# A change to a kernel

A Trainium2 kernel in Tile. Each change is traced through the code before it is run; then its result is given, and at the end why.

## The inputs

From the reference program:

~~~python
D_MODEL = 1024
BATCH = 1
SEQ = 512
DEPTH = 1
DEC_BATCH = 8
DEC_SEQ = 4
PAST_LEN = 4096
PAGE_SIZE = 128
N_META = 16
D_MIX = D_MODEL
D_MLSTM = D_MIX // 2
D_LRU = D_MIX - D_MLSTM
MLSTM_HEADS = 4
MLSTM_HEAD_DIM = D_MLSTM // MLSTM_HEADS
LRU_BLOCKS = 8
LRU_BLOCK_DIM = D_LRU // LRU_BLOCKS
CONV_WIDTH = 4
LRU_C = 8.0
CHUNK = 64
D_FF = ((8 * D_MODEL // 3 + 127) // 128) * 128
EPS = 1e-6
SPLITS = [D_MLSTM, 2 * D_MLSTM, 3 * D_MLSTM, 4 * D_MLSTM, 4 * D_MLSTM + MLSTM_HEADS,
          4 * D_MLSTM + 2 * MLSTM_HEADS, 4 * D_MLSTM + 2 * MLSTM_HEADS + D_LRU]
D_IN = 4 * D_MLSTM + 2 * MLSTM_HEADS + 2 * D_LRU
kernel_name = "hymba_mlstm_rglru_macaron_step"
~~~

The reference program's inputs, by name, type and shape:

~~~text
x_prompt: float32 [1, 512, 1024]
x_sample: float32 [8, 4, 1024]
state_mlstm_C: float32 [1, 8, 4, 128, 128]
state_mlstm_n: float32 [1, 8, 4, 128]
state_mlstm_m: float32 [1, 8, 4]
state_lru_h: float32 [1, 8, 512]
state_conv: float32 [1, 8, 3, 512]
meta_tokens: float32 [16, 1024]
g_ff1: float32 [1, 1024]
w_ff1_gate: float32 [1, 1024, 2816]
w_ff1_up: float32 [1, 1024, 2816]
w_ff1_down: float32 [1, 2816, 1024]
g_mix: float32 [1, 1024]
w_in: float32 [1, 1024, 3080]
b_gates: float32 [1, 8]
conv_w: float32 [1, 4, 512]
conv_b: float32 [1, 512]
w_rg_a: float32 [1, 8, 64, 64]
b_rg_a: float32 [1, 512]
w_rg_x: float32 [1, 8, 64, 64]
b_rg_x: float32 [1, 512]
lru_lambda: float32 [1, 512]
g_mlstm_out: float32 [1, 512]
g_lru_out: float32 [1, 512]
w_out: float32 [1, 1024, 1024]
g_ff2: float32 [1, 1024]
w_ff2_gate: float32 [1, 1024, 2816]
w_ff2_up: float32 [1, 1024, 2816]
w_ff2_down: float32 [1, 2816, 1024]
g_final: float32 [1024]
~~~

## The kernel

This version passes the check below.

~~~python
from contextlib import ExitStack
import concourse.bass as bass
import concourse.tile as tile
from concourse import mybir
from concourse._compat import with_exitstack
F32 = mybir.dt.float32
F32R = mybir.dt.float32r
AF = mybir.ActivationFunctionType
ALU = mybir.AluOpType
PSUM = bass.MemoryType.PSUM
P = 128
KD = 8
KF = 22
T = 560
C16 = 16
TQ = T - C16
NP = 528
NB = 8
H = 4
EPS = 1e-6
NEG = -1e30
G1, GM, G2, GF = 0, 8, 16, 24
CW = 32
CB = 48
BA = 52
BX = 56
LAM = 60
GH = 64
GL = 68
CS = 72
H0 = 168
N0 = 200
NCONST = 232
WO = (0, 512, 912, 1184, 1328, 1344)
WTOT = 1376
T0 = (16, 128, 256, 384, 512)
KROWS = (128, 128, 128, 128, 16, 32)
O_HP, O_HS, O_CP, O_CS, O_NP, O_NS = 0, 4, 36, 48, 144, 148
NOUT = 180
@with_exitstack
def hymba_step(ctx, tc, xT, wgu1, wdn1, win, wout, wgu2, wdn2, consts, small, c0t, wrg,
               y, o_small, o_m, o_cp, o_cs):
    nc = tc.nc
    act, dve, pool, pe = nc.scalar, nc.vector, nc.gpsimd, nc.tensor
    cst = ctx.enter_context(tc.tile_pool(name="cst", bufs=1))
    xsp = ctx.enter_context(tc.tile_pool(name="xsp", bufs=1))
    wp = ctx.enter_context(tc.tile_pool(name="wp", bufs=3))
    tp = ctx.enter_context(tc.tile_pool(name="tp", bufs=5))
    psm = ctx.enter_context(tc.tile_pool(name="psm", bufs=3, space=PSUM))
    psa = ctx.enter_context(tc.tile_pool(name="psa", bufs=2, space=PSUM))
    chunks = []
    def ff_chunks(wgu, wdn):
        for f in range(KF):
            chunks.append((wgu[f, 0], 1024))
            chunks.append((wgu[f, 1], 1024))
        for d in range(KD):
            for c, n in ((0, 1024), (1024, 1024), (2048, 768)):
                chunks.append((wdn[d, :, c:c + n], n))
    ff_chunks(wgu1, wdn1)
    for i in range(25):
        chunks.append((win[i], 1024))
    for d in range(KD):
        chunks.append((wout[d], 1024))
    ff_chunks(wgu2, wdn2)
    ready = {}
    state = {"emit": 0, "use": 0}
    AHEAD = 2
    def w_tiles(i):
        raw = wp.tile([P, 1024], F32, tag="raw", name="raw")
        hi = wp.tile([P, 1024], F32R, tag="hi", name="whi")
        lo = wp.tile([P, 1024], F32R, tag="lo", name="wlo")
        ready[i] = (hi, lo)
        return raw, hi, lo
    def w_part(i, t, c, n):
        raw, hi, lo = t
        nc.sync.dma_start(raw[:, c:c + n], chunks[i][0][:, c:c + n])
        act.copy(hi[:, c:c + n], raw[:, c:c + n])
        dve.tensor_tensor(lo[:, c:c + n], raw[:, c:c + n], hi[:, c:c + n], op=ALU.subtract)
    def prep_to(i):
        while state["emit"] <= min(i, len(chunks) - 1):
            j = state["emit"]
            w_part(j, w_tiles(j), 0, chunks[j][1])
            state["emit"] += 1
    def next_w():
        i = state["use"]
        state["use"] += 1
        prep_to(i + AHEAD)
        return ready.pop(i)
    def split_mm(ps, w, ks, xh, xl, c0, first, last, hfs=(0, 1), wk=None):
        wh, wl = w
        n = (T - c0) // 2
        for j, k in enumerate(ks):
            kk = k if wk is None else wk[j]
            ws = slice(kk * P, (kk + 1) * P)
            for i, (a, b) in enumerate(((wh, xh), (wh, xl), (wl, xh))):
                for hf in hfs:
                    pe.matmul(ps[:, hf, :n], a[:, ws], b[k][:, c0 + hf * n:c0 + hf * n + n],
                              start=first and j == 0 and i == 0,
                              stop=last and j == len(ks) - 1 and i == 2)
    def mm_tile(name="ps"):
        return psm.tile([P, 2, 512], F32, tag="mm", name=name)
    def aux_tile(name="aux"):
        return psa.tile([P, 512], F32, tag="aux", name=name)
    def halves(ap, n):
        return ap.rearrange("p (a b) -> p a b", a=2, b=n)
    X = cst.tile([P, KD, T], F32, name="X")
    C = cst.tile([P, NCONST], F32, name="C")
    sm = cst.tile([H, 10], F32, name="sm")
    eps_c = cst.tile([P, 1], F32, name="eps_c")
    pool.memset(eps_c, EPS)
    one_m = {}
    for n in (1024, 512, 128, 1):
        one_m[n] = cst.tile([P, P], F32, name=f"ones{n}")
        pool.memset(one_m[n], 1.0 / n)
    osm = cst.tile([P, NOUT], F32, name="osm")
    om = cst.tile([H, 9], F32, name="om")
    dum = cst.tile([P, 1], F32, name="dum")
    def new_xs():
        hi = [xsp.tile([P, T], F32R, tag=f"xh{k}", name=f"xh{k}") for k in range(KD)]
        lo = [xsp.tile([P, T], F32R, tag=f"xl{k}", name=f"xl{k}") for k in range(KD)]
        return hi, lo
    def newton(r, v, t, c=0.0):
        dve.scalar_tensor_tensor(t, v, c, r, op0=ALU.add, op1=ALU.mult)
        dve.scalar_tensor_tensor(t, t, -0.5, r, op0=ALU.mult, op1=ALU.mult)
        dve.scalar_tensor_tensor(r, t, 1.5, r, op0=ALU.add, op1=ALU.mult)
    def rsqrt(r, v, t):
        act.activation(r, v, AF.Abs_reciprocal_sqrt, bias=eps_c)
        newton(r, v, t, EPS)
    def tmp(name="tmp"):
        return tp.tile([P, T], F32, tag="t", name=name)
    class Norm:
        def __init__(self, gcol, c0):
            self.g, self.c0 = gcol, c0
            self.acc = cst.tile([P, T], F32, tag="acc", name="acc")
            self.r = cst.tile([P, T], F32, tag="r", name="r")
            self.hi = self.lo = None
        def split(self, d):
            c0 = self.c0
            if d == 0:
                self.hi, self.lo = new_xs()
            x = X[:, d, c0:]
            g = C[:, self.g + d:self.g + d + 1]
            act.activation(self.hi[d][:, c0:], x, AF.Identity, scale=g)
            dve.scalar_tensor_tensor(self.lo[d][:, c0:], x, g, self.hi[d][:, c0:].bitcast(F32),
                                     op0=ALU.mult, op1=ALU.subtract)
        def square(self, d):
            c0 = self.c0
            x = X[:, d, c0:]
            if d == 0:
                act.activation(self.acc[:, c0:], x, AF.Square)
            else:
                s = tmp("sq")
                act.activation(s[:, c0:], x, AF.Square)
                pool.tensor_tensor(self.acc[:, c0:], self.acc[:, c0:], s[:, c0:], op=ALU.add)
        def add(self, d):
            self.split(d)
            self.square(d)
        def finish(self):
            c0 = self.c0
            n = (T - c0) // 2
            t = tmp("rn")
            for hf in range(2):
                o = slice(c0 + hf * n, c0 + hf * n + n)
                ps = aux_tile("psn")
                pe.matmul(ps[:, :n], one_m[1024], self.acc[:, o], start=True, stop=True)
                rsqrt(self.r[:, o], ps[:, :n], t[:, o])
            return self.r
    def ffn_up(nrm, c0, hh, hl, f, pg, pu, r):
        n = (T - c0) // 2
        t, u = tmp("t"), tmp("u")
        tv, uv, rv = t[:, c0:], u[:, c0:], r[:, c0:]
        dve.tensor_tensor(halves(tv, n), pg[:, :, :n], halves(rv, n), op=ALU.mult)
        act.activation(tv, tv, AF.Silu)
        dve.tensor_tensor(halves(uv, n), pu[:, :, :n], halves(rv, n), op=ALU.mult)
        dve.tensor_tensor(uv, uv, tv, op=ALU.mult)
        act.copy(hh[f][:, c0:], uv)
        dve.tensor_tensor(hl[f][:, c0:], uv, hh[f][:, c0:], op=ALU.subtract)
    CK = [(0, 8), (8, 16), (16, 22)]
    def down_mm(ps, w3, hh, hl, c0, hfs=(0, 1), ck=CK):
        for c, (a, b) in enumerate(ck):
            w = next_w() if w3 is None else w3[c]
            split_mm(ps, w, range(a, b), hh, hl, c0, a == 0, b == KF, hfs, range(b - a))
    def h_tiles(hp):
        return ([hp.tile([P, T], F32R, name=f"hh{f}") for f in range(KF)],
                [hp.tile([P, T], F32R, name=f"hl{f}") for f in range(KF)])
    def resid(ps, d, c0, hfs=(0, 1)):
        n = (T - c0) // 2
        xv = halves(X[:, d, c0:], n)[:, hfs[0]:hfs[-1] + 1]
        dve.scalar_tensor_tensor(xv, ps[:, hfs[0]:hfs[-1] + 1, :n], 0.5, xv, op0=ALU.mult, op1=ALU.add)
    n1 = Norm(G1, 0)
    nc.sync.dma_start(C, consts)
    nc.sync.dma_start(X[:, 0, :], xT[0])
    act.activation(dum, eps_c, AF.Identity)
    wt = [w_tiles(i) for i in range(3)]
    state["emit"] = 3
    with tc.tile_pool(name="hp1", bufs=1) as hp:
        hh, hl = h_tiles(hp)
        p3 = [mm_tile("pg"), mm_tile("pu"), mm_tile("pg")]
        have_x, have_w, done = -1, [0, 0, 0], [0, 0, 0]
        for kind, j in (("w", 0), ("x", 0), ("x", 1), ("w", 1), ("x", 2), ("w", 2), ("x", 3), ("w", 0), ("x", 4),
                        ("w", 1), ("x", 5), ("w", 2), ("x", 6), ("x", 7)):
            if kind == "w":
                w_part(j, wt[j], have_w[j] * P, 512)
                have_w[j] += 4
            else:
                if j:
                    nc.sync.dma_start(X[:, j, :], xT[j])
                n1.split(j)
                n1.square(j)
                have_x = j
            if (kind, j) == ("x", 7):
                r = n1.finish()
            for i in range(3):
                ks = range(done[i], min(have_x + 1, have_w[i]))
                if ks:
                    split_mm(p3[i], ready[i], ks, n1.hi, n1.lo, 0, ks[0] == 0, ks[-1] == KD - 1)
                    done[i] = ks[-1] + 1
        nc.sync.dma_start(sm, small)
        for i in range(3):
            next_w()
        for f in range(KF):
            pg, pu = (p3[0], p3[1]) if f == 0 else (p3[2] if f == 1 else mm_tile("pg"), mm_tile("pu"))
            if f > 1:
                split_mm(pg, next_w(), range(KD), n1.hi, n1.lo, 0, True, True)
            if f > 0:
                split_mm(pu, next_w(), range(KD), n1.hi, n1.lo, 0, True, True)
            ffn_up(n1, 0, hh, hl, f, pg, pu, r)
        nm = Norm(GM, 0)
        for d in range(KD):
            ps = mm_tile("pd")
            down_mm(ps, None, hh, hl, 0)
            resid(ps, d, 0)
            nm.add(d)
    n2 = Norm(G2, C16)
    mixer(tc, dict(locals()))
    with tc.tile_pool(name="hp2", bufs=1) as hp:
        hh, hl = h_tiles(hp)
        r = None
        for f in range(KF):
            pg, pu = mm_tile("pg"), mm_tile("pu")
            split_mm(pg, next_w(), range(KD), n2.hi, n2.lo, C16, True, True)
            if r is None:
                r = n2.finish()
            split_mm(pu, next_w(), range(KD), n2.hi, n2.lo, C16, True, True)
            ffn_up(n2, C16, hh, hl, f, pg, pu, r)
        act.activation(dum, hl[KF - 1][:, C16:C16 + 1].bitcast(F32), AF.Abs_reciprocal_sqrt)
        acc = cst.tile([P, T], F32, tag="acc", name="acc")
        rf = cst.tile([P, T], F32, tag="r", name="rf")
        g = [C[:, GF + d:GF + d + 1] for d in range(KD)]
        def out_square(d, hf):
            x, o = X[:, d, C16 + 272 * hf:C16 + 272 * hf + 272], slice(272 * hf, 272 * hf + 272)
            if d == 0:
                act.activation(acc[:, o], x, AF.Square)
            else:
                s = tmp("sq")
                act.activation(s[:, :272], x, AF.Square)
                if d == KD - 1:
                    act.activation(x, x, AF.Identity, scale=g[d])
                    return s
                pool.tensor_tensor(acc[:, o], acc[:, o], s[:, :272], op=ALU.add)
            act.activation(x, x, AF.Identity, scale=g[d])
        for d in range(KD - 2):
            ps = mm_tile("pd")
            down_mm(ps, None, hh, hl, C16)
            resid(ps, d, C16)
            for hf in range(2):
                out_square(d, hf)
        nx = len(chunks) - 3
        prep_to(nx - 1)
        wh, wl = new_xs()
        w7, ck7 = [], []
        for c, (a, b) in enumerate(CK):
            raw = wp.tile([P, 1024], F32, tag="raw", name="raw")
            nc.sync.dma_start(raw[:, :(b - a) * P], chunks[nx + c][0])
            for k in range(a, b, 4):
                n = min(4, b - k)
                src = raw[:, (k - a) * P:(k - a + n) * P]
                hi, lo = wh[len(w7)], wl[len(w7)]
                act.copy(hi[:, :n * P], src)
                dve.tensor_tensor(lo[:, :n * P], src, hi[:, :n * P], op=ALU.subtract)
                w7.append((hi, lo))
                ck7.append((k, k + n))
        w67 = ([ready.pop(nx - 3 + i) for i in range(3)], w7)
        pd = [mm_tile("pd6"), mm_tile("pd7")]
        for hf in range(2):
            for j in range(2):
                down_mm(pd[j], w67[j], hh, hl, C16, (hf,), (CK, ck7)[j])
                resid(pd[j], KD - 2 + j, C16, (hf,))
                last = out_square(KD - 2 + j, hf)
            ps = aux_tile("psf")
            o = slice(272 * hf, 272 * hf + 272)
            pe.matmul(ps[:, :272], one_m[1024], acc[:, o], start=True, stop=False)
            pe.matmul(ps[:, :272], one_m[1024], last[:, :272], start=False, stop=True)
            rsqrt(rf[:, o], ps[:, :272], tmp("rn")[:, :272])
            for d in range(KD):
                x = X[:, d, C16 + 272 * hf:C16 + 272 * hf + 272]
                eng = pool if d in (2, 5) else dve
                eng.tensor_tensor(x, x, rf[:, o], op=ALU.mult)
            for a, b in ((0, 4), (4, 8)):
                nc.sync.dma_start(y[a:b, :, o].rearrange("d p t -> p d t"),
                                  X[:, a:b, C16 + 272 * hf:C16 + 272 * hf + 272])
@with_exitstack
def mixer(ctx, tc, e):
    nc = tc.nc
    act, dve, pool, pe = nc.scalar, nc.vector, nc.gpsimd, nc.tensor
    C, X, sm, om, osm, one_m = e["C"], e["X"], e["sm"], e["om"], e["osm"], e["one_m"]
    nm, n2 = e["nm"], e["n2"]
    mm_tile, aux_tile, halves = e["mm_tile"], e["aux_tile"], e["halves"]
    next_w, split_mm, newton = e["next_w"], e["split_mm"], e["newton"]
    eps_c = e["eps_c"]
    mp = ctx.enter_context(tc.tile_pool(name="mix", bufs=1))
    dp = ctx.enter_context(tc.tile_pool(name="rows", bufs=1, space=bass.MemoryType.DRAM))
    def slot(name="slot", dtype=F32):
        return mp.tile([P, 592], dtype, tag="s", name=name, bufs=24)
    ident = mp.tile([P, P], F32, name="ident")
    pool.memset(ident, 0.0)
    pool.affine_select(out=ident, in_=ident, compare_op=ALU.not_equal, fill=1.0, base=0,
                       pattern=[[-1, P]], channel_multiplier=1)
    cmask = mp.tile([P, P], F32, name="cmask")
    pool.memset(cmask, 0.0)
    pool.affine_select(out=cmask, in_=cmask, compare_op=ALU.is_ge, fill=NEG, base=0,
                       pattern=[[1, P]], channel_multiplier=-1)
    smask = mp.tile([32, NB, 4], F32, name="smask")
    pool.memset(smask, 0.0)
    pool.affine_select(out=smask, in_=smask, compare_op=ALU.is_ge, fill=NEG, base=0,
                       pattern=[[4, NB], [1, 4]], channel_multiplier=-1)
    pool.affine_select(out=smask, in_=smask, compare_op=ALU.is_ge, fill=NEG, base=0,
                       pattern=[[-4, NB], [0, 4]], channel_multiplier=1)
    seqm = mp.tile([96, NB], F32, name="seqm")
    pool.memset(seqm, 1.0)
    for i in range(3):
        sl = seqm[32 * i:32 * i + 32]
        pool.affine_select(out=sl, in_=sl, compare_op=ALU.is_ge, fill=0.0, base=0,
                           pattern=[[-4, NB]], channel_multiplier=1)
        pool.affine_select(out=sl, in_=sl, compare_op=ALU.is_ge, fill=0.0, base=3,
                           pattern=[[4, NB]], channel_multiplier=-1)
    keep = mp.tile([H, T], F32, name="keep")
    pool.memset(keep, 1.0)
    pool.memset(keep[:, 0:512].rearrange("p (a b) -> p a b", b=128)[:, :, 0:1], 0.0)
    pool.memset(keep[:, NP:].rearrange("p (a b) -> p a b", b=4)[:, :, 0:1], 0.0)
    lam = C[:, LAM:LAM + 4]
    lc = mp.tile([P, 8, 4], F32, name="lc")
    ab, ex, sp, nsp4, sp2, hba, hbx, lt = (lc[:, i, :] for i in range(8))
    act.activation(ab, lam, AF.Abs)
    act.activation(ex, ab, AF.Exp, scale=-1.0)
    log1p_series(dve, mp, ex, lt)
    dve.tensor_scalar(ab, lam, -1.0, 0.0, op0=ALU.mult, op1=ALU.max)
    dve.tensor_tensor(sp, ab, lt, op=ALU.add)
    dve.tensor_scalar(nsp4, sp, -4.0, None, op0=ALU.mult)
    dve.tensor_scalar(sp2, sp, 2.0, None, op0=ALU.mult)
    dve.tensor_scalar(hba, C[:, BA:BA + 4], 0.5, None, op0=ALU.mult)
    dve.tensor_scalar(hbx, C[:, BX:BX + 4], 0.5, None, op0=ALU.mult)
    gh2 = mp.tile([P, H], F32, name="gh2")
    dve.tensor_scalar(gh2, C[:, GH:GH + 4], 0.5, None, op0=ALU.mult)
    wrg = mp.tile([P, 2, 4, P], F32, name="wrg")
    pool.memset(wrg, 0.0)
    for g in range(2):
        for hf in range(2):
            nc.scalar.dma_start(wrg[64 * hf:64 * hf + 64, g, :, 64 * hf:64 * hf + 64], e["wrg"][g, hf])
    ps = mm_tile("pgate")
    split_mm(ps, next_w(), range(KD), nm.hi, nm.lo, 0, True, True)
    r = nm.finish()
    def row(name):
        return slot(name)[:H, :T]
    ig, lf, t1, t2 = row("ig"), row("lf"), row("t1"), row("t2")
    gfull = slot("gfull")
    gf = gfull[32:32 + H, :T]
    dve.tensor_tensor(halves(ig, 280), ps[0:H, :, :280], halves(r[0:H, :], 280), op=ALU.mult)
    dve.tensor_tensor(halves(gf, 280), ps[32:32 + H, :, :280], halves(r[32:32 + H, :], 280), op=ALU.mult)
    dve.tensor_scalar(ig, ig, sm[:, 0:1], None, op0=ALU.add)
    act.activation(t2, gf, AF.Identity)
    dve.tensor_scalar(t2, t2, sm[:, 1:2], None, op0=ALU.add)
    act.activation(t1, t2, AF.Abs)
    act.activation(t1, t1, AF.Exp, scale=-1.0)
    act.activation(t1, t1, AF.Ln, bias=1.0)
    dve.scalar_tensor_tensor(lf, t2, 0.0, t1, op0=ALU.min, op1=ALU.subtract)
    def seq(ap, j):
        return ap[:, NP:T].rearrange("p (b j) -> p b j", j=4)[:, :, j]
    m0 = sm[:, 2:10]
    d0, d1, mrow, beta = row("d0"), row("d1"), row("mrow"), row("beta")
    dve.tensor_copy(d0, lf)
    dve.memset(seq(d0, 0), NEG)
    dve.tensor_copy(d1, ig)
    dve.tensor_tensor(seq(d1, 0), seq(lf, 0), m0, op=ALU.add)
    dve.tensor_tensor(seq(d1, 0), seq(d1, 0), seq(ig, 0), op=ALU.max)
    dve.tensor_tensor_scan(mrow, d0, d1, 0.0, op0=ALU.add, op1=ALU.max)
    dve.tensor_tensor_scan(beta, keep, lf, 0.0, op0=ALU.mult, op1=ALU.add)
    A, Bc, E, WS = row("A"), row("Bc"), row("E"), row("WS")
    dve.tensor_tensor(A, beta, mrow, op=ALU.subtract)
    dve.tensor_tensor(Bc, ig, beta, op=ALU.subtract)
    act.activation(E, mrow, AF.Exp, scale=-1.0)
    dve.tensor_scalar(E, E, 1e17, None, op0=ALU.min)
    act.activation(E, E, AF.Square, scale=EPS ** 0.5)
    Wi = mp.tile([H, NB, 4], F32, name="Wi")
    dve.tensor_tensor(Wi, A[:, NP:T].rearrange("p (b j) -> p b j", j=4),
                      m0.unsqueeze(2).to_broadcast([H, NB, 4]), op=ALU.add)
    act.activation(Wi, Wi, AF.Exp)
    rows = dp.tile([3, H, TQ], F32, name="rows")
    nc.sync.dma_start(rows[0], A[:, C16:])
    nc.sync.dma_start(rows[1], E[:, C16:])
    nc.sync.dma_start(rows[2, :, :32], Wi.rearrange("p b j -> p (b j)"))
    dve.tensor_copy(om[:, 0:1], mrow[:, NP - 1:NP])
    dve.tensor_copy(om[:, 1:9], seq(mrow, 3))
    nc.sync.dma_start(e["o_m"], om)
    def blk3(ap, n):
        return ap.rearrange("p (a b) -> p a b", a=n, b=P)
    R1, R23 = row("R1"), row("R23")
    tot = beta[:, 0:384].rearrange("p (a b) -> p a b", b=P)[:, :, P - 1:P]
    dve.tensor_tensor(blk3(R1[:, :384], 3), blk3(Bc[:, :384], 3), tot.to_broadcast([H, 3, P]), op=ALU.add)
    dve.tensor_tensor(blk3(R23[:, :256], 2), blk3(R1[:, :256], 2),
                      tot[:, 1:3].to_broadcast([H, 2, P]), op=ALU.add)
    dve.tensor_scalar(R23[:, 256:384], R23[:, 0:128], beta[:, 383:384], None, op0=ALU.add)
    al = A[:, NP - 1:NP]
    dve.tensor_scalar(WS[:, 0:128], R23[:, 256:384], al, None, op0=ALU.add)
    dve.tensor_scalar(WS[:, 128:256], R23[:, 128:256], al, None, op0=ALU.add)
    dve.tensor_scalar(WS[:, 256:384], R1[:, 256:384], al, None, op0=ALU.add)
    dve.tensor_scalar(WS[:, 384:NP], Bc[:, 384:NP], al, None, op0=ALU.add)
    ws3 = mp.tile([H, 3, 32], F32, name="ws3")
    dve.tensor_tensor(ws3[:, 0, :].rearrange("p (b j) -> p b j", j=4),
                      Bc[:, NP:T].rearrange("p (b j) -> p b j", j=4),
                      seq(A, 3).unsqueeze(2).to_broadcast([H, NB, 4]), op=ALU.add)
    dve.tensor_copy(ws3[:, 1:3, :], ws3[:, 0:1, :].to_broadcast([H, 2, 32]))
    PAIR = {(0, 1): 4, (0, 2): 5, (0, 3): 6, (1, 2): 7, (1, 3): 8, (2, 3): 9}
    col = mp.tile([P, 18, H], F32, name="col")
    wm = mp.tile([96, H, NB], F32R, name="wm")
    def columns():
        pc = aux_tile("pcol")
        def to_col(i, src):
            n = src.shape[-1]
            pe.matmul(pc[:n, i * H:i * H + H], src, ident[:H, :H], start=True, stop=True)
        for b in range(4):
            to_col(b, Bc[:, b * P:b * P + P])
            to_col(10 + b, WS[:, b * P:b * P + P])
        to_col(4, R1[:, 0:128])
        to_col(7, R1[:, 128:256])
        to_col(9, R1[:, 256:384])
        to_col(5, R23[:, 0:128])
        to_col(8, R23[:, 128:256])
        to_col(6, R23[:, 256:384])
        to_col(14, Bc[:, 512:NP])
        to_col(15, WS[:, 512:NP])
        to_col(16, Bc[:, NP:T])
        to_col(17, ws3.rearrange("p a b -> p (a b)"))
        flat = col.rearrange("p a h -> p (a h)")
        dve.tensor_copy(flat[:, 0:10 * H], pc[:, 0:10 * H])
        dve.tensor_copy(flat[:16, 14 * H:15 * H], pc[:16, 14 * H:15 * H])
        dve.tensor_copy(flat[:32, 16 * H:17 * H], pc[:32, 16 * H:17 * H])
        act.activation(flat[:, 10 * H:14 * H], pc[:, 10 * H:14 * H], AF.Exp)
        act.activation(flat[:16, 15 * H:16 * H], pc[:16, 15 * H:16 * H], AF.Exp)
        act.activation(flat[:96, 17 * H:18 * H], pc[:96, 17 * H:18 * H], AF.Exp)
        wsp = mp.tile([96, H], F32R, name="wsp")
        dve.tensor_copy(wsp, col[:96, 17, :])
        dve.tensor_tensor(wsp[64:96, :], col[64:96, 17, :], wsp[64:96, :].bitcast(F32), op=ALU.subtract)
        dve.tensor_tensor(wm, wsp.bitcast(F32).unsqueeze(2).to_broadcast([96, H, NB]),
                          seqm.unsqueeze(1).to_broadcast([96, H, NB]), op=ALU.mult)
    def proj(c0):
        ps = mm_tile("pz")
        split_mm(ps, next_w(), range(KD), nm.hi, nm.lo, c0, True, True)
        return ps
    def evac(ps, c0, scale=None, name="z"):
        n = (T - c0) // 2
        o = slot(name)
        ov, rv = halves(o[:, :T - c0], n), halves(r[:, c0:], n)
        if scale is None:
            dve.tensor_tensor(ov, ps[:, :, :n], rv, op=ALU.mult)
        else:
            dve.scalar_tensor_tensor(ov, ps[:, :, :n], scale, rv, op0=ALU.mult, op1=ALU.mult)
        return o
    hlru = [None] * 4
    lacc = mp.tile([P, TQ], F32, name="lacc")
    U = 584
    def smp(ap, j0, j1):
        return ap[:, 531:587].rearrange("p (b j) -> p b j", j=7)[:, :, j0:j1]
    def lru(ct):
        ps = proj(0)
        xp = slot("xp")
        pool.memset(xp[:, 0:3], 0.0)
        pool.tensor_copy(smp(xp, 0, 3),
                         C[:, CS + 24 * ct:CS + 24 * ct + 24].rearrange("p (b j) -> p b j", j=3))
        dve.tensor_tensor(xp[:, 3:283], ps[:, 0, :280], r[:, :280], op=ALU.mult)
        dve.tensor_tensor(xp[:, 283:531], ps[:, 1, :248], r[:, 280:NP], op=ALU.mult)
        dve.tensor_tensor(smp(xp, 3, 7), ps[:, 1, 248:280].rearrange("p (b j) -> p b j", j=4),
                          r[:, NP:T].rearrange("p (b j) -> p b j", j=4), op=ALU.mult)
        pool.tensor_copy(osm[:, O_CP + 3 * ct:O_CP + 3 * ct + 3], xp[:, 528:531])
        pool.tensor_copy(osm[:, O_CS + 24 * ct:O_CS + 24 * ct + 24].rearrange("p (b j) -> p b j", j=3),
                         smp(xp, 4, 7))
        xc = slot("xc")
        w = lambda j: C[:, CW + 4 * ct + j:CW + 4 * ct + j + 1]
        dve.tensor_scalar(xc[:, :U], xp[:, 0:U], w(0), C[:, CB + ct:CB + ct + 1], op0=ALU.mult, op1=ALU.add)
        for j in range(1, 4):
            dve.scalar_tensor_tensor(xc[:, :U], xp[:, j:j + U], w(j), xc[:, :U], op0=ALU.mult, op1=ALU.add)
        th = []
        for g, hb in ((0, hba), (1, hbx)):
            yield
            pz = mm_tile("prg")
            for hf in range(2):
                pe.matmul(pz[:, hf, :292], wrg[:, g, ct, :], xc[:, hf * 292:hf * 292 + 292], start=True, stop=True)
            t = slot("th")
            act.activation(halves(t[:, :U], 292), pz[:, :, :292], AF.Tanh, bias=hb[:, ct:ct + 1], scale=0.5)
            th.append(t[:, :U])
        tr, ti = th
        a0, tt = slot("a0")[:, :U], slot("tt")[:, :U]
        act.activation(a0, tr, AF.Exp, bias=nsp4[:, ct:ct + 1], scale=nsp4[:, ct:ct + 1])
        act.activation(tt, tr, AF.Tanh, bias=sp2[:, ct:ct + 1], scale=sp2[:, ct:ct + 1])
        act.activation(tr, tt, AF.Sqrt)
        dve.tensor_scalar(a0, a0, 0.5, 0.5, op0=ALU.mult, op1=ALU.add)
        dve.scalar_tensor_tensor(tt, tt, 1.0, a0, op0=ALU.add, op1=ALU.mult)
        dve.scalar_tensor_tensor(a0, tt, 2.0, a0, op0=ALU.subtract, op1=ALU.mult)
        dve.scalar_tensor_tensor(ti, ti, 1.0, xc[:, :U], op0=ALU.add, op1=ALU.mult)
        pool.tensor_tensor(tr, tr, a0, op=ALU.mult)
        dve.scalar_tensor_tensor(ti, ti, -1.0, tr, op0=ALU.mult, op1=ALU.mult)
        dve.tensor_scalar(a0, a0, -2.0, -1.0, op0=ALU.mult, op1=ALU.add)
        def start(ap):
            return ap[:, 528:584].rearrange("p (b j) -> p b j", j=7)[:, :, 2]
        pool.memset(start(a0), 0.0)
        pool.tensor_copy(start(ti), C[:, H0 + 8 * ct:H0 + 8 * ct + 8])
        hs = slot("hs")
        dve.tensor_tensor_scan(hs[:, :U], a0, ti, 0.0, op0=ALU.mult, op1=ALU.add)
        hlru[ct] = hs
        pool.tensor_copy(osm[:, O_HP + ct:O_HP + ct + 1], hs[:, NP - 1:NP])
        pool.tensor_copy(osm[:, O_HS + 8 * ct:O_HS + 8 * ct + 8], smp(hs, 3, 4)[:, :, 0])
        sq = slot("lsq") if ct else lacc
        act.activation(sq[:, :512], hs[:, C16:NP], AF.Square)
        act.activation(sq[:, 512:TQ].rearrange("p (b j) -> p b j", j=4), smp(hs, 0, 4), AF.Square)
        if ct:
            pool.tensor_tensor(lacc, lacc, sq[:, :TQ], op=ALU.add)
    hn = [None] * H
    def head(h):
        c0 = mp.tile([P, NB, P], F32, tag="c0", name="c0", bufs=2)
        nc.scalar.dma_start(c0, e["c0t"][h])
        Ab, Eb = slot("Ab"), slot("Eb")
        Wb = mp.tile([P, NB, 4], F32, tag="Wb", name="Wb", bufs=2)
        nc.sync.dma_start(Ab[:, :TQ], rows[0, h].partition_broadcast(P))
        nc.sync.dma_start(Eb[:, :TQ], rows[1, h].partition_broadcast(P))
        nc.sync.dma_start(Wb.rearrange("p b j -> p (b j)"), rows[2, h, :32].partition_broadcast(P))
        kT = evac(proj(0), 0, 128 ** -0.5, "kT")
        yield
        qT = evac(proj(C16), C16, None, "qT")
        yield
        vT = evac(proj(0), 0, None, "vT")
        yield
        Am = slot("Am")
        pool.tensor_tensor(Am[:, 0:112], Ab[:, 0:112], cmask[:, 16:128], op=ALU.add)
        pool.tensor_tensor(blk3(Am[:, 112:496], 3), blk3(Ab[:, 112:496], 3),
                           cmask.unsqueeze(1).to_broadcast([P, 3, P]), op=ALU.add)
        pool.tensor_copy(Am[:, 496:512], Ab[:, 496:512])
        pool.tensor_tensor(Am[:16, 512:528], Ab[:16, 496:512], cmask[:16, :16], op=ALU.add)
        pool.tensor_tensor(Am[:32, 528:560], Ab[:32, 512:544], smask.rearrange("p b j -> p (b j)"), op=ALU.add)
        W = mp.tile([P, WTOT], F32, tag="W", name="W")
        def wexp(o, n, src, c, rows=P):
            act.activation(W[:rows, o:o + n], src[:rows], AF.Exp, bias=col[:rows, c, h:h + 1])
        for i in range(4):
            for j in range(i, 4):
                a = max(C16, 128 * j)
                b = 128 * (j + 1) if j < 3 else NP
                wexp(WO[i] + a - T0[i], b - a, (Am if i == j else Ab)[:, a - C16:b - C16], i if i == j else PAIR[i, j])
        wexp(WO[4], 16, Am[:, 512:528], 14, 16)
        wexp(WO[5], 32, Am[:, 528:560], 16, 32)
        kv3 = mp.tile([P, 2, 3, 32], F32, tag="kv3", name="kv3", bufs=2)
        pool.tensor_copy(kv3[:, 0], kT[:, NP:T].unsqueeze(1).to_broadcast([P, 3, 32]))
        pool.tensor_copy(kv3[:, 1], vT[:, NP:T].unsqueeze(1).to_broadcast([P, 3, 32]))
        pA, pB = mm_tile("pA"), aux_tile("pB")
        def score(dst, i):
            ks = kT[:, 128 * i:128 * i + KROWS[i]] if i < 4 else kT[:, 512:NP] if i == 4 else kT[:, NP:T]
            qs = qT[:, T0[i] - C16:512] if i < 5 else qT[:, 512:TQ]
            pe.matmul(dst, ks, qs, start=True, stop=True)
        score(pA[:, 0, :512], 0)
        score(pA[:, 1, :400], 1)
        score(pA[:16, 1, 400:416], 4)
        score(pA[:32, 1, 416:448], 5)
        score(pB[:, 0:272], 2)
        score(pB[:, 272:416], 3)
        for rws, src, o, n in ((P, pA[:, 0, :512], 0, 512), (P, pA[:, 1, :400], 512, 400),
                               (P, pB[:, :416], 912, 416), (16, pA[:16, 1, 400:416], 1328, 16),
                               (32, pA[:32, 1, 416:448], 1344, 32)):
            dve.tensor_tensor(W[:rws, o:o + n], src, W[:rws, o:o + n], op=ALU.mult)
        D = slot("D")
        pool.tensor_tensor(D[:, 112:512], W[:, 112:512], W[:, 512:912], op=ALU.add)
        pool.tensor_tensor(D[:, 240:512], D[:, 240:512], W[:, 912:1184], op=ALU.add)
        pool.tensor_tensor(D[:, 368:512], D[:, 368:512], W[:, 1184:1328], op=ALU.add)
        pool.tensor_tensor(D[:16, 496:512], D[:16, 496:512], W[:16, 1328:1344], op=ALU.add)
        K = mp.tile([P, 5, P], F32, tag="K", name="K", bufs=1)
        V = mp.tile([P, 5, 132], F32, tag="V", name="V", bufs=2)
        V5 = mp.tile([32, P], F32, tag="V5", name="V5", bufs=2)
        K5s = mp.tile([96, P], F32R, tag="K5s", name="K5s", bufs=2)
        V5s = mp.tile([96, P], F32R, tag="V5s", name="V5s", bufs=2)
        v5w = mp.tile([96, P], F32, tag="v5w", name="v5w", bufs=1)
        pool.memset(V[:, :, 128:129], 1.0)
        for src, dst, j in ((vT, V, 1), (kT, K, 0)):
            pt, pt2 = aux_tile("pt"), aux_tile("pt2")
            for i in range(4):
                pe.transpose(pt[:, 128 * i:128 * i + 128], src[:, 128 * i:128 * i + 128], ident)
            pe.transpose(pt2[:16, 0:128], src[:, 512:NP], ident)
            pe.transpose(pt2[:96, 128:256], kv3[:, j].rearrange("p a b -> p (a b)"), ident)
            act.copy(dst[:, 0:4, :P], blk3(pt, 4))
            act.copy(dst[:16, 4, :P], pt2[:16, 0:128])
            if j:
                act.copy(V5, pt2[:32, 128:256])
                act.activation(v5w, pt2[:96, 128:256], AF.Identity, scale=col[:96, 17, h:h + 1])
                act.copy(V5s, v5w)
                dve.tensor_tensor(V5s[64:96], v5w[64:96], V5s[64:96].bitcast(F32), op=ALU.subtract)
            else:
                act.copy(K5s, pt2[:96, 128:256])
                dve.tensor_tensor(K5s[32:64], pt2[32:64, 128:256], K5s[32:64].bitcast(F32), op=ALU.subtract)
        Vm = mp.tile([96, NB, P], F32R, tag="Vm", name="Vm")
        dve.tensor_tensor(Vm, V5s.bitcast(F32).unsqueeze(1).to_broadcast([96, NB, P]),
                          seqm.unsqueeze(2).to_broadcast([96, NB, P]), op=ALU.mult)
        yield
        qw = mp.tile([P, NB, 4], F32, tag="qw", name="qw", bufs=2)
        qn = mp.tile([P, NB, 4], F32, tag="qn", name="qn", bufs=2)
        pool.tensor_tensor(qw, qT[:, 512:TQ].rearrange("p (b j) -> p b j", j=4), Wb, op=ALU.mult)
        n0 = C[:, N0 + 8 * h:N0 + 8 * h + 8]
        pool.tensor_tensor(qn, qw, n0.unsqueeze(2).to_broadcast([P, NB, 4]), op=ALU.mult)
        pn, pd = mm_tile("pn"), aux_tile("pden")
        for i in range(5):
            a = T0[i] - C16
            pe.matmul(pn[:, 0, a:512], V[:KROWS[i], i, :P], W[:KROWS[i], WO[i]:WO[i] + 512 - a],
                      start=i == 0, stop=i == 4)
        pe.matmul(pn[:, 1, 0:32], V5, W[:32, WO[5]:WO[5] + 32], start=True, stop=False)
        for b in range(NB):
            pe.matmul(pn[:, 1, 4 * b:4 * b + 4], c0[:, b, :], qw[:, b, :], start=False, stop=b == NB - 1)
        pe.matmul(pd[:, 0:112], one_m[1], W[:, 0:112], start=True, stop=True)
        pe.matmul(pd[:, 112:512], one_m[1], D[:, 112:512], start=True, stop=True)
        pe.matmul(pn[:, 1, 64:96], one_m[1][:32, :], W[:32, WO[5]:WO[5] + 32], start=True, stop=False)
        pe.matmul(pn[:, 1, 64:96], one_m[1], qn.rearrange("p b j -> p (b j)"), start=False, stop=True)
        sq, dd, rs, o = slot("sq"), slot("dd"), slot("rs"), slot("hn")
        act.activation(sq[:, :512], pn[:, 0, :], AF.Square)
        act.activation(sq[:, 512:TQ], pn[:, 1, :32], AF.Square)
        act.activation(dd[:, :512], pd, AF.Square, scale=EPS ** 0.5)
        act.activation(dd[:, 512:TQ], pn[:, 1, 64:96], AF.Square, scale=EPS ** 0.5)
        act.copy(o[:, :512], pn[:, 0, :])
        act.copy(o[:, 512:TQ], pn[:, 1, :32])
        dve.tensor_tensor(dd[:, :TQ], dd[:, :TQ], Eb[:, :TQ], op=ALU.max)
        dve.tensor_tensor(K[:, 0:4, :], K[:, 0:4, :], col[:, 10:14, h:h + 1].to_broadcast([P, 4, P]), op=ALU.mult)
        dve.tensor_scalar(K[:16, 4, :], K[:16, 4, :], col[:16, 15, h:h + 1], None, op0=ALU.mult)
        yield
        pv, pv2 = aux_tile("pv"), aux_tile("pv2")
        pe.matmul(pv[:, :272], one_m[128], sq[:, 0:272], start=True, stop=True)
        pe.matmul(pv2[:, :272], one_m[128], sq[:, 272:TQ], start=True, stop=True)
        dve.tensor_tensor(dd[:, :272], pv[:, :272], dd[:, :272], op=ALU.add)
        dve.tensor_tensor(dd[:, 272:TQ], pv2[:, :272], dd[:, 272:TQ], op=ALU.add)
        act.activation(rs[:, :TQ], dd[:, :TQ], AF.Abs_reciprocal_sqrt)
        newton(rs[:, :TQ], dd[:, :TQ], slot("nt")[:, :TQ])
        dve.scalar_tensor_tensor(o[:, :TQ], o[:, :TQ], gh2[:, h:h + 1], rs[:, :TQ], op0=ALU.mult, op1=ALU.mult)
        hn[h] = o
        yield
        px = mm_tile("px")
        for hf in range(2):
            pe.matmul(px[:, hf, :], K5s, Vm[:, 4 * hf:4 * hf + 4, :].rearrange("p b e -> p (b e)"),
                      start=True, stop=True)
        pool.tensor_tensor(c0, c0, Wb[:, :, 3:4].to_broadcast([P, NB, P]), op=ALU.mult)
        cf = c0.rearrange("p (a b) e -> p a (b e)", a=2)
        dve.tensor_tensor(cf, cf, px, op=ALU.add)
        nc.sync.dma_start(e["o_cs"][h], c0)
        py = aux_tile("py")
        pe.matmul(py[:, 256:264], K5s, wm[:, h, :], start=True, stop=True)
        ns = osm[:, O_NS + 8 * h:O_NS + 8 * h + 8]
        dve.tensor_tensor(ns, n0, Wb[:, :, 3], op=ALU.mult)
        dve.tensor_tensor(ns, ns, py[:, 256:264], op=ALU.add)
        for i in range(5):
            pe.matmul(py[:, 0:129], K[:KROWS[i], i, :], V[:KROWS[i], i, 0:129], start=i == 0, stop=i == 4)
        cp = mp.tile([P, P], F32, tag="cp", name="cp", bufs=2)
        act.copy(cp, py[:, :P])
        dve.tensor_copy(osm[:, O_NP + h:O_NP + h + 1], py[:, P:P + 1])
        nc.sync.dma_start(e["o_cp"][h], cp)
    yg = [None] * 4
    def gate_lru(ct):
        o = evac(proj(C16), C16, None, "yg")
        act.activation(o[:, :TQ], o[:, :TQ], AF.Gelu_apprx_tanh)
        yg[ct] = o
        if rl:
            mix_lru(ct)
    mh, ml = [None] * 8, [None] * 8
    def mix_split(k, o):
        mh[k], ml[k] = slot("mh", F32R), slot("ml", F32R)
        act.copy(mh[k][:, C16:T], o[:, :TQ])
        dve.tensor_tensor(ml[k][:, C16:T], o[:, :TQ], mh[k][:, C16:T].bitcast(F32), op=ALU.subtract)
    rl = []
    def norm_lru():
        pl, px = aux_tile("pl"), aux_tile("pl2")
        rr, t = slot("rl"), slot("rlt")
        for i, ps in enumerate((pl, px)):
            o = slice(272 * i, 272 * i + 272)
            pe.matmul(ps[:, :272], one_m[512], lacc[:, o], start=True, stop=True)
            act.activation(rr[:, o], ps[:, :272], AF.Abs_reciprocal_sqrt, bias=eps_c)
            newton(rr[:, o], ps[:, :272], t[:, o], EPS)
        rl.append(rr)
        for ct in range(4):
            if yg[ct] is not None:
                mix_lru(ct)
    def mix_lru(ct):
        hs = hlru[ct]
        g = C[:, GL + ct:GL + ct + 1]
        lh = slot("lh")
        dve.scalar_tensor_tensor(lh[:, :512], hs[:, C16:NP], g, rl[0][:, :512], op0=ALU.mult, op1=ALU.mult)
        dve.scalar_tensor_tensor(lh[:, 512:TQ].rearrange("p (b j) -> p b j", j=4), smp(hs, 0, 4), g,
                                 rl[0][:, 512:TQ].rearrange("p (b j) -> p b j", j=4), op0=ALU.mult, op1=ALU.mult)
        o = yg[ct]
        dve.tensor_tensor(o[:, :TQ], o[:, :TQ], lh[:, :TQ], op=ALU.mult)
        mix_split(4 + ct, o)
    def gate_head(h):
        o = evac(proj(C16), C16, None, "o")
        act.activation(o[:, :TQ], o[:, :TQ], AF.Tanh, scale=0.5)
        dve.scalar_tensor_tensor(o[:, :TQ], o[:, :TQ], 1.0, hn[h][:, :TQ], op0=ALU.add, op1=ALU.mult)
        mix_split(h, o)
    heads, lrus = [head(h) for h in range(H)], [lru(ct) for ct in range(4)]
    def go(what, i):
        next((heads if what in "kqvSNFG" else lrus)[i], None)
    plan = ["k0 q0 v0 x0", columns, "k1 S0 x1 N0 a0 q1 b0 F0 v1 G0",
            "x2 S1 a1 k2 N1 b1 q2 F1 a2 v2 G1 b2 x3 S2 k3 N2 a3 q3 F2 b3 v3 G2 o0 S3 y0 N3 o1 F3 y1", norm_lru,
            "G3 y2 y3 o2 o3"]
    for part in plan:
        if callable(part):
            part()
            continue
        for what, i in part.split():
            if what == "o":
                gate_head(int(i))
            elif what == "y":
                gate_lru(int(i))
            else:
                go(what, int(i))
    nc.sync.dma_start(e["o_small"], osm)
    order = [4, 5, 6, 7, 0, 1, 2, 3]
    for d in range(KD):
        ps = mm_tile("po")
        split_mm(ps, next_w(), order, mh, ml, C16, True, True)
        xv = halves(X[:, d, C16:], 272)
        dve.tensor_tensor(xv, ps[:, :, :272], xv, op=ALU.add)
        n2.add(d)
def log1p_series(dve, mp, x, out):
    s = mp.tile([P, 3, 4], F32, name="l1p")
    z, z2, acc = s[:, 0, :], s[:, 1, :], s[:, 2, :]
    dve.tensor_scalar(z, x, 2.0, None, op0=ALU.add)
    dve.reciprocal(z, z)
    dve.tensor_tensor(z, z, x, op=ALU.mult)
    dve.tensor_tensor(z2, z, z, op=ALU.mult)
    n = 8
    dve.tensor_scalar(acc, z2, 0.0, 2.0 / (2 * n + 1), op0=ALU.mult, op1=ALU.add)
    for k in range(n - 1, -1, -1):
        dve.tensor_tensor(acc, acc, z2, op=ALU.mult)
        dve.tensor_scalar(acc, acc, 2.0 / (2 * k + 1), None, op0=ALU.add)
    dve.tensor_tensor(out, acc, z, op=ALU.mult)
def kernel(**inputs):
    import numpy as np
    import concourse.bacc as bacc
    from concourse.bass_utils import run_bass_kernel_spmd
    a = {k: np.asarray(v) for k, v in inputs.items()}
    f = np.ascontiguousarray
    def ff(gate, up, down):
        g, u = (w[0].reshape(KD, P, KF, P).transpose(2, 1, 0, 3).reshape(KF, 1, P, 1024) for w in (gate, up))
        dn = down[0].reshape(KF, P, KD, P).transpose(2, 1, 0, 3).reshape(KD, P, KF * P)
        return f(np.concatenate([g, u], axis=1)), f(dn)
    x = np.concatenate([a["meta_tokens"], a["x_prompt"][0], a["x_sample"].reshape(32, 1024)], axis=0)
    wi = a["w_in"][0]
    gates = np.zeros((1024, P), wi.dtype)
    gates[:, 0:4] = wi[:, 2048:2052]
    gates[:, 32:36] = wi[:, 2052:2056]
    base = dict(q=0, k=512, v=1024, o=1536, x=2056, y=2568)
    tiles = [gates]
    for what, i in "k0 q0 v0 x0 k1 x1 q1 v1 x2 k2 q2 v2 x3 k3 q3 v3 o0 y0 o1 y1 y2 y3 o2 o3".split():
        c = base[what] + P * int(i)
        tiles.append(wi[:, c:c + P])
    win = np.stack(tiles).reshape(25, KD, P, P).transpose(0, 2, 1, 3).reshape(25, P, 1024)
    wout = a["w_out"][0].reshape(KD, P, KD, P).transpose(2, 1, 0, 3).reshape(KD, P, 1024)
    def vec(v, n):
        return v.reshape(n, P).T
    consts = np.concatenate([
        vec(a["g_ff1"], 8), vec(a["g_mix"], 8), vec(a["g_ff2"], 8), vec(a["g_final"], 8),
        a["conv_w"][0].reshape(4, 4, P).transpose(2, 1, 0).reshape(P, 16),
        vec(a["conv_b"], 4), vec(a["b_rg_a"], 4), vec(a["b_rg_x"], 4), vec(a["lru_lambda"], 4),
        vec(a["g_mlstm_out"], 4), vec(a["g_lru_out"], 4),
        a["state_conv"][0].reshape(NB, 3, 4, P).transpose(3, 2, 0, 1).reshape(P, 96),
        a["state_lru_h"][0].reshape(NB, 4, P).transpose(2, 1, 0).reshape(P, 32),
        a["state_mlstm_n"][0].transpose(2, 1, 0).reshape(P, 32)], axis=1)
    bg = a["b_gates"][0]
    small = np.concatenate([bg[0:4, None], bg[4:8, None], a["state_mlstm_m"][0].T], axis=1)
    c0t = a["state_mlstm_C"][0].transpose(1, 3, 0, 2)
    wrg = np.stack([a[n][0].reshape(4, 2, 64, 64).transpose(1, 2, 0, 3) for n in ("w_rg_a", "w_rg_x")])
    wgu1, wdn1 = ff(a["w_ff1_gate"], a["w_ff1_up"], a["w_ff1_down"])
    wgu2, wdn2 = ff(a["w_ff2_gate"], a["w_ff2_up"], a["w_ff2_down"])
    arrays = dict(xT=x.T.reshape(KD, P, T), wgu1=wgu1, wdn1=wdn1, win=win, wout=wout, wgu2=wgu2, wdn2=wdn2,
                  consts=consts, small=small, c0t=c0t, wrg=wrg)
    arrays = {"in_" + k: f(v) for k, v in arrays.items()}
    outs = dict(y=(KD, P, TQ), o_small=(P, NOUT), o_m=(H, 9), o_cp=(H, P, P), o_cs=(H, P, NB, P))
    nc = bacc.Bacc("TRN2", target_bir_lowering=False, num_devices=1)
    args = [nc.dram_tensor(k, v.shape, mybir.dt.from_np(v.dtype), kind="ExternalInput").ap() for k, v in arrays.items()]
    args += [nc.dram_tensor("out_" + k, s, F32, kind="ExternalOutput").ap() for k, s in outs.items()]
    with tile.TileContext(nc, schedule_with_timeline_sim=True) as tc:
        hymba_step(tc, *args)
    res = run_bass_kernel_spmd(nc, [arrays], core_ids=[0]).results[0]
    got = {k: np.asarray(res["out_" + k]) for k in outs}
    yt = got["y"].reshape(1024, TQ).T
    s = got["o_small"]
    chan = lambda v: v.reshape(P, 4, -1).transpose(2, 1, 0)
    return (f(yt[:512])[None], f(yt[512:]).reshape(NB, 4, 1024),
            f(got["o_cp"].transpose(0, 2, 1))[None, None],
            f(s[:, O_NP:O_NP + 4].T)[None, None],
            f(got["o_m"][:, 0])[None, None],
            f(chan(s[:, O_HP:O_HP + 4]).reshape(1, 1, 512)),
            f(chan(s[:, O_CP:O_CP + 12]).reshape(1, 1, 3, 512)),
            f(got["o_cs"].transpose(2, 0, 3, 1))[None],
            f(s[:, O_NS:O_NS + 32].reshape(P, 4, NB).transpose(2, 1, 0))[None],
            f(got["o_m"][:, 1:9].T)[None],
            f(chan(s[:, O_HS:O_HS + 32]).reshape(1, NB, 512)),
            f(chan(s[:, O_CS:O_CS + 96]).reshape(1, NB, 3, 512)))
~~~

## The check

Each version is built for the chip and then run in the instruction-level simulator with its race detector on. The run must end, and the outputs must be finite and agree with the reference within bounds. A version can fail by a data race, a semaphore race, a deadlock, NaN or inf, wrong values, a read of memory that it has not written, or a refusal by the build. The simulator fills memory that was never written with NaN and refuses most reads of bytes that still belong to an earlier tile. Tile gives a tile its slot at its first write; tiles of one tag take their slots in the order in which the code first writes them, while other ready work may be reordered; a deadlock over slots is found when the kernel is built.

## Change 1, to the kernel above

~~~diff
--- before.py
+++ after.py
@@ -188,43 +188,45 @@
         xv = halves(X[:, d, c0:], n)[:, hfs[0]:hfs[-1] + 1]
         dve.scalar_tensor_tensor(xv, ps[:, hfs[0]:hfs[-1] + 1, :n], 0.5, xv, op0=ALU.mult, op1=ALU.add)
     n1 = Norm(G1, 0)
-    nc.sync.dma_start(C, consts)
+    nc.sync.dma_start(C[:, :8], consts[:, :8])
     nc.sync.dma_start(X[:, 0, :], xT[0])
     act.activation(dum, eps_c, AF.Identity)
-    wt = [w_tiles(i) for i in range(3)]
-    state["emit"] = 3
+    wt = [w_tiles(i) for i in range(2)]
+    state["emit"] = 2
     with tc.tile_pool(name="hp1", bufs=1) as hp:
         hh, hl = h_tiles(hp)
-        p3 = [mm_tile("pg"), mm_tile("pu"), mm_tile("pg")]
-        have_x, have_w, done = -1, [0, 0, 0], [0, 0, 0]
-        for kind, j in (("w", 0), ("x", 0), ("x", 1), ("w", 1), ("x", 2), ("w", 2), ("x", 3), ("w", 0), ("x", 4),
-                        ("w", 1), ("x", 5), ("w", 2), ("x", 6), ("x", 7)):
+        p2 = [mm_tile("pg"), mm_tile("pu")]
+        have_x, have_w, done = -1, [0, 0], [0, 0]
+        for kind, j, n in (("w", 0, 2), ("x", 0, 0), ("x", 1, 0), ("w", 1, 2), ("x", 2, 0), ("w", 0, 2), ("x", 3, 0),
+                           ("w", 1, 2), ("x", 4, 0), ("w", 0, 4), ("x", 5, 0), ("w", 1, 4), ("x", 6, 0), ("x", 7, 0)):
             if kind == "w":
-                w_part(j, wt[j], have_w[j] * P, 512)
-                have_w[j] += 4
+                w_part(j, wt[j], have_w[j] * P, n * P)
+                have_w[j] += n
             else:
                 if j:
                     nc.sync.dma_start(X[:, j, :], xT[j])
                 n1.split(j)
                 n1.square(j)
                 have_x = j
-            if (kind, j) == ("x", 7):
-                r = n1.finish()
-            for i in range(3):
+            for i in range(2):
                 ks = range(done[i], min(have_x + 1, have_w[i]))
                 if ks:
-                    split_mm(p3[i], ready[i], ks, n1.hi, n1.lo, 0, ks[0] == 0, ks[-1] == KD - 1)
+                    split_mm(p2[i], ready[i], ks, n1.hi, n1.lo, 0, ks[0] == 0, ks[-1] == KD - 1)
                     done[i] = ks[-1] + 1
         nc.sync.dma_start(sm, small)
-        for i in range(3):
+        nc.sync.dma_start(C[:, 8:], consts[:, 8:])
+        for i in range(2):
             next_w()
         for f in range(KF):
-            pg, pu = (p3[0], p3[1]) if f == 0 else (p3[2] if f == 1 else mm_tile("pg"), mm_tile("pu"))
-            if f > 1:
+            pg, pu = p2 if f == 0 else (mm_tile("pg"), None)
+            if f == 1:
+                r = n1.finish()
+                ffn_up(n1, 0, hh, hl, 0, *p2, r)
+            if f > 0:
                 split_mm(pg, next_w(), range(KD), n1.hi, n1.lo, 0, True, True)
-            if f > 0:
+                pu = mm_tile("pu")
                 split_mm(pu, next_w(), range(KD), n1.hi, n1.lo, 0, True, True)
-            ffn_up(n1, 0, hh, hl, f, pg, pu, r)
+                ffn_up(n1, 0, hh, hl, f, pg, pu, r)
         nm = Norm(GM, 0)
         for d in range(KD):
             ps = mm_tile("pd")
@@ -706,8 +708,8 @@
     heads, lrus = [head(h) for h in range(H)], [lru(ct) for ct in range(4)]
     def go(what, i):
         next((heads if what in "kqvSNFG" else lrus)[i], None)
-    plan = ["k0 q0 v0 x0", columns, "k1 S0 x1 N0 a0 q1 b0 F0 v1 G0",
-            "x2 S1 a1 k2 N1 b1 q2 F1 a2 v2 G1 b2 x3 S2 k3 N2 a3 q3 F2 b3 v3 G2 o0 S3 y0 N3 o1 F3 y1", norm_lru,
+    plan = ["k0 q0 v0 x0 k1", columns, "S0 x1 a0 q1 N0 b0 v1 F0",
+            "G0 x2 S1 a1 k2 N1 b1 q2 F1 a2 v2 G1 b2 x3 S2 k3 N2 a3 q3 F2 b3 v3 G2 o0 S3 y0 N3 o1 F3 y1", norm_lru,
             "G3 y2 y3 o2 o3"]
     for part in plan:
         if callable(part):
~~~

### Trace

1. Diff, in order.
 - `C` load: `C[:, :8]` early, `C[:, 8:]` after the start-up loop; tile `C` in `cst`, 232 columns.
 - `wt`/`state["emit"]`: 3 to 2; tags `raw`, `hi`, `lo` (3 buffers each).
 - `p3` of three `mm` tiles becomes `p2` of two; `mm` has 3 slots of 2 banks.
 - Start-up schedule: triples `(kind, j, n)`, weight pieces of 2, 2, 4 blocks.
 - `n1.finish()` leaves the loop for `f == 1`; touches `aux`, tag `t`, `r`.
 - First `next_w` loop: 3 trips to 2; gate/up loop rearranged, `ffn_up` for f=0 inside trip f=1.
 - `plan`: `k1` before `columns`; `a0 q1` before `N0`; `v1` before `F0`; `G0` moved to the next string. Touches tag `s` (24 slots), `c0`, `Wb`, `W`, `K`, `V`, `Vm`, and the chunk order.

2. Does any instruction read `C` columns 8 and up before their load? `n1 = Norm(G1, 0)` with G1 = 0 reads `C[:, self.g + d:self.g + d + 1]`, columns 0 to 7, in `split`. The next reader is `nm.add(d)`, columns 8 to 15, traced after `nc.sync.dma_start(C[:, 8:], consts[:, 8:])`. The mixer's `lam`, `CW`, `CS`, `N0` and the final `GF` are later still. 8 + 224 = 232 columns, no gap and no overlap. Each DMA has matching shapes, [128, 8] and [128, 224]. Tile derives the waits from these accesses, so each reader waits for the DMA that wrote its column.

3. Start-up loop by hand, with `have_x`, `have_w`, `done`.
 - w0,2: columns 0:256 of tile 0; `have_x` = -1, `range(0, 0)` is empty.
 - x0: i=0 gets k 0, `start` true; i=1 has `have_w` 0, empty.
 - x1: i=0 gets k 1.
 - w1,2: i=1 gets k 0,1 with `start`.
 - x2: both capped at 2, nothing.
 - w0,2: columns 256:512, i=0 gets k 2. x3: i=0 gets k 3.
 - w1,2: i=1 gets 2,3. x4: both capped at 4.
 - w0,4: columns 512:1024, i=0 gets 4. x5: i=0 gets 5.
 - w1,4: i=1 gets 4,5. x6: both 6. x7: both 7, `ks[-1] == KD - 1` sets `stop`.
 Each operand is covered once, 8 blocks, and 256+256+512 = 1024 columns are written. A block is used only when k < `have_w` and k ≤ `have_x`, so no NaN column of `hi` or `lo` is read.

4. Could one accumulation group clear the other's bits? On trn2 the Trainium skill states that a first matmul clears the written-bits of its whole 2 KiB bank. Each `[P, 2, 512]` tile puts `hf` 0 and 1 in separate banks, and the two tiles are live together in different slots. Each bank gets one starting matmul, then 23 without the flag. Interleaving is across banks only.

5. The new loop name `n` in `hymba_step`: does a nested function read it? `w_part`, `halves`, `split_mm`, `Norm.finish`, `ffn_up` and `resid` bind their own `n`; `out_square` uses none. `mixer` takes named entries of `e` and not `n`. The rebinding has no reader.

6. Weight counters. `emit` = 2 after `wt`. First `next_w`: i=0, `prep_to(2)` emits chunk 2, the third slot. Second: i=1, `prep_to(3)` emits chunk 3, in the slot of chunk 0, whose matmuls are all in the finished loop. Trip f=1: gate pops chunk 2 = `wgu[1, 0]` after emitting 4 (chunk 1's matmuls are traced already); up pops chunk 3 = `wgu[1, 1]` after emitting 5, which needs chunk 2's slot, and the gate matmuls of chunk 2 precede it. Trip f=21 takes chunks 42 and 43; the down projection then starts at 44, where `wdn` begins. No chunk is skipped or doubled.

7. Gate/up loop and PSUM. f=0: `pg, pu = p2`, nothing issued. f=1: `mm_tile("pg")` is only symbolic; `finish` writes `n1.r`; `ffn_up(..., 0, *p2, r)` reads both `p2` tiles and writes `hh[0]`, `hl[0]`; then `pg` is written in the third slot, `pu` takes a slot that `p2` releases. Does `pu` wait on anything later? Its slot needs only `ffn_up` of f=0, traced before. f=2 reuses slots freed by f=0 and f=1. The last trip writes `hh[21]`. All 22 hidden tiles are written once before `down_mm`, and `r` is bound before use.
 `finish` reads `acc`, complete after `n1.square(7)`. Tag `t` holds `rn`, then `t` and `u`: three of five.

8. Chunk order in the mixer. Host order after the gate tile: k0 q0 v0 x0 k1 x1 q1 v1 x2 k2. The plan's projection steps: `k0 q0 v0 x0 k1`, then `x1`, `q1`, `v1`, `x2`, `k2`. S, N, F, G, a and b call no `proj`. The order agrees; from `G0` on the plan is the earlier one.

9. Generator stages. Head: k, q, v, S, N, F, G are consecutive resumptions; head 0 gets `k0 q0 v0 S0 N0 F0 G0`, and head 1 `k1 q1 v1 S1`. Lru 0 gets `x0 a0 b0`. Does something before `columns` read `col` or `wm`? `k1` loads `c0`, `Ab`, `Eb`, `Wb` and evacuates `kT`; `rows` is filled by DMAs traced earlier. The first `col` reader is `wexp` in `S0`, after `columns`.

10. Can tag `s` run out with `k1` early? Live at entry: Bc, WS, R1, R23 = 4. k0 adds 3, q0 1, v0 1: 9. x0 peaks at 11 and leaves xc: 10. k1 adds 3: 13. `columns` frees 4: 9. S0 adds Am and D, ends with Eb0, qT0, D0, xc0, Ab1, Eb1, kT1 = 7. x1 leaves 8 (peak 9), a0 9, q1 10. N0 adds sq, dd, hn: 13, then frees Eb0, qT0, D0. b0 peaks at 14 and leaves 9, v1 makes 10, F0 peaks at 12. All are below 24, and each holder's last reader precedes the allocation that might need it, so there is no cycle. After `G0` the live set is the former one.

11. Small-buffer tags. `W`, `K`, `Vm` have one buffer: written in S0, `W` last read in N0, `K` and `Vm` in G0; S1 comes after `G0 x2`. `c0` and `Wb` have two: heads 0 and 1; head 2 starts at k2, after G0. The PSUM tiles of S, N, F, G and lru are drained inside one stage, so moving stages whole keeps `aux` at two live and `mm` at one.

12. Weighing. SBUF shapes and sizes are unchanged, and each instruction keeps its engine and memory. The riskiest new access is the f=1 trip, where `pu` must get a slot while `p2` waits for `n1.finish()`; `ffn_up(n1, 0, hh, hl, 0, *p2, r)` before both `split_mm` calls closes it. The slot count of step 10 closes the plan change. No fault was found; the forecast is a pass.

Verdict before the run: it passes the check (chance of passing: 94 in 100).

### Result

The version passed the check.

## Why change 1 passed

A near version deadlocked:

~~~text
DeadlockException: Deadlock detected!
Tile V_5573 (needed by I-5578, InstMemset from kernel.py::590) is waiting for a slot of tag 'V' (without tag= or offset=, a tile's tag is its name) of pool 'mix' (bufs=2); all of that tag's slots are held by V_4696, V_5100.
Tile K_5099 (needed by I-5128, InstTensorCopy from kernel.py::597) is waiting for a slot of tag 'K' (without tag= or offset=, a tile's tag is its name) of pool 'mix' (bufs=1); all of that tag's slots are held by K_4695.
[cut]
~~~

From that version to this one:

~~~diff
--- before.py
+++ after.py
@@ -220,9 +220,9 @@
         for f in range(KF):
             pg, pu = p2 if f == 0 else (mm_tile("pg"), None)
+            if f == 1:
+                r = n1.finish()
+                ffn_up(n1, 0, hh, hl, 0, *p2, r)
             if f > 0:
                 split_mm(pg, next_w(), range(KD), n1.hi, n1.lo, 0, True, True)
-                if f == 1:
-                    r = n1.finish()
-                    ffn_up(n1, 0, hh, hl, 0, *p2, r)
                 pu = mm_tile("pu")
                 split_mm(pu, next_w(), range(KD), n1.hi, n1.lo, 0, True, True)
@@ -710,5 +710,5 @@
         next((heads if what in "kqvSNFG" else lrus)[i], None)
     plan = ["k0 q0 v0 x0 k1", columns, "S0 x1 a0 q1 N0 b0 v1 F0",
-            "x2 S1 G0 a1 k2 N1 b1 q2 F1 a2 v2 G1 b2 x3 S2 k3 N2 a3 q3 F2 b3 v3 G2 o0 S3 y0 N3 o1 F3 y1", norm_lru,
+            "G0 x2 S1 a1 k2 N1 b1 q2 F1 a2 v2 G1 b2 x3 S2 k3 N2 a3 q3 F2 b3 v3 G2 o0 S3 y0 N3 o1 F3 y1", norm_lru,
             "G3 y2 y3 o2 o3"]
     for part in plan:
~~~

The place where it could most easily break is the single `K` slot. `K = mp.tile([P, 5, P], F32, tag="K", name="K", bufs=1)` is first written in each head's S stage by `act.copy(dst[:, 0:4, :P], blk3(pt, 4))`, and last read in its G stage by the `py[:, 0:129]` matmuls. The plan string `"G0 x2 S1 a1 ...` keeps G0 ahead of S1, so head 0's last reads precede head 1's first write.

The near version had `"x2 S1 G0 a1 ...`. Its message names `K_5099` waiting in a tensor copy for the slot held by `K_4695`. `V_5573` waits behind `V_4696` and `V_5100`; `V` is read by those same `py` matmuls.

A likely closing link, which the cut message does not print: S1's `pt` and `pt2` for `kT` hold both `aux` slots until the blocked copy and the copies behind it drain them, while G0's `py` needs an `aux` slot later in tag order. The order rule is the check's: tiles of a tag are first written in code order. A slot frees only after its holder's last access.

The other hunk moves `n1.finish()` and `ffn_up` ahead of the gate matmuls. The printed part of the message names no tile from there; that move alone was not run.

On a chip. No chip run of this version is shown, and a pass in the simulator leaves that open.

The trace in hindsight. Step 11 decided it: "`K` and `Vm` in G0; S1 comes after `G0 x2`". Step 12 ranked the f=1 trip riskier than this, and credited step 10's count with closing the plan change, which needed step 11's `K` order too. False, all harmless: step 5, "The new loop name `n`": `for n in (1024, 512, 128, 1)` already bound it in `hymba_step`. Step 9, "The first `col` reader is `wexp` in `S0`": `dve.tensor_copy(wsp, col[:96, 17, :])` inside `columns` reads it first. Step 10, "b0 peaks at 14": 10 plus th, a0 and tt is 13; xc and tt have their last readers before hs is written. By the same count, N0's "13" is 11, because qT0 and D0 have their last readers before sq is written, and "F0 peaks at 12" is 11, because sq has its last reader before rs is written. The pass settles the slot doubts of steps 7, 10 and 11 for the build. No step rested on left-out lines.

To carry over. When stages of interleaved generators are reordered in a Tile kernel, check for each tag with `bufs=1` that the stage with the old tile's last read is traced before the stage with the next tile's first write, and see which PSUM slots that stage holds while it waits.
